# A change to a kernel

A Trainium2 kernel in Tile. Each change is traced through the code before it is run; then its result is given, and at the end why.

## The inputs

From the reference program:

~~~python
D_MODEL = 1024
BATCH = 1
SEQ = 1024
DEPTH = 1
NSA_HEADS = 8
NSA_KV_GROUPS = 2
NSA_HPG = NSA_HEADS // NSA_KV_GROUPS
NSA_HEAD_DIM = 64
N_NSA_BRANCH = 3
CMP_LEN = 32
CMP_STRIDE = 16
CMP_HIDDEN = 128
SLC_LEN = 64
SLC_TOPK = 16
WINDOW = 512
Q_BLOCK = 128
FORCE_SCORE = 1.0e4
GLA_HEADS = 4
GLA_DK = 64
GLA_DV = 128
GLA_GATE_RANK = 16
GLA_GATE_TAU = 16.0
GLA_CHUNK = 64
ROPE_THETA = 500000.0
ROPE_DIM = NSA_HEAD_DIM // 4
D_FF = (8 * D_MODEL + 3 * 256 - 1) // (3 * 256) * 256
EPS = 1e-6
NEG_INF = -1e30
NSA_Q_COLS = NSA_HEADS * NSA_HEAD_DIM
NSA_KV_COLS = N_NSA_BRANCH * 2 * NSA_KV_GROUPS * NSA_HEAD_DIM
NSA_GATE_COLS = NSA_HEADS * N_NSA_BRANCH
GLA_QK_COLS = GLA_HEADS * GLA_DK
GLA_V_COLS = GLA_HEADS * GLA_DV
MERGE_COLS = 2 * D_MODEL
IN_COLS = NSA_Q_COLS + NSA_KV_COLS + NSA_GATE_COLS + 2 * GLA_QK_COLS + 2 * GLA_V_COLS + GLA_GATE_RANK + MERGE_COLS
kernel_name = 'hybrid_nsa_gla_gated_merge_block'
_drawn_inputs = setup_inputs
def setup_inputs(seed: int = 0) -> dict:
    key = jax.random.key(seed)
    ks = jax.random.split(key, 20)
    L = DEPTH
    def nrm(k, shape, scale):
        return jax.random.normal(k, shape, jnp.float32) * scale
    flat_blk = CMP_LEN * NSA_HEAD_DIM
    return {
        'x': nrm(ks[0], (BATCH, SEQ, D_MODEL), 1.0),
        'norm_mix': 1.0 + nrm(ks[1], (L, D_MODEL), 0.02),
        'w_in': nrm(ks[2], (L, D_MODEL, IN_COLS), D_MODEL ** -0.5),
        'cmp_pe_k': nrm(ks[3], (L, CMP_LEN, NSA_HEAD_DIM), 0.1),
        'cmp_pe_v': nrm(ks[4], (L, CMP_LEN, NSA_HEAD_DIM), 0.1),
        'cmp_k_w1': nrm(ks[5], (L, flat_blk, CMP_HIDDEN), flat_blk ** -0.5),
        'cmp_k_w2': nrm(ks[6], (L, CMP_HIDDEN, NSA_HEAD_DIM), CMP_HIDDEN ** -0.5),
        'cmp_v_w1': nrm(ks[7], (L, flat_blk, CMP_HIDDEN), flat_blk ** -0.5),
        'cmp_v_w2': nrm(ks[8], (L, CMP_HIDDEN, NSA_HEAD_DIM), CMP_HIDDEN ** -0.5),
        'gla_gate_w2': nrm(ks[9], (L, GLA_GATE_RANK, GLA_QK_COLS), GLA_GATE_RANK ** -0.5),
        'gla_gate_b': nrm(ks[10], (L, GLA_QK_COLS), 0.1),
        'gla_norm': 1.0 + nrm(ks[11], (L, GLA_DV), 0.02),
        'w_up_nsa': nrm(ks[12], (L, NSA_Q_COLS, D_MODEL), NSA_Q_COLS ** -0.5),
        'w_up_gla': nrm(ks[13], (L, GLA_V_COLS, D_MODEL), GLA_V_COLS ** -0.5),
        'w_out': nrm(ks[14], (L, D_MODEL, D_MODEL), D_MODEL ** -0.5),
        'norm_ffn': 1.0 + nrm(ks[15], (L, D_MODEL), 0.02),
        'w_ffn_gate': nrm(ks[16], (L, D_MODEL, D_FF), D_MODEL ** -0.5),
        'w_ffn_up': nrm(ks[17], (L, D_MODEL, D_FF), D_MODEL ** -0.5),
        'w_ffn_down': nrm(ks[18], (L, D_FF, D_MODEL), D_FF ** -0.5),
        'norm_final': 1.0 + nrm(ks[19], (D_MODEL,), 0.02),
    }
def setup_inputs(seed=0):
    import zlib
    import numpy as np
    out = dict(_drawn_inputs(seed))
    spreads = {}
    factors = {'norm_mix': 3.578,
     'cmp_pe_k': 8.0,
     'cmp_pe_v': 20.92,
     'gla_gate_b': 3.536,
     'gla_norm': 7.603,
     'norm_ffn': 11.771,
     'norm_final': 8.021}
    for name, (base, spread) in spreads.items():
        noise = np.random.default_rng([zlib.crc32(name.encode()), seed]).standard_normal(out[name].shape)
        drawn = base * np.exp(spread * noise) if base else spread * noise
        out[name] = jnp.asarray(drawn.astype(out[name].dtype))
    for name, factor in factors.items():
        out[name] = (out[name] * factor).astype(out[name].dtype)
    return out
~~~

## The kernel

This version passes the check below. Parts that the changes do not touch are left out, as marked.

~~~python
from collections import deque
from contextlib import ExitStack
import numpy as np
import concourse.bass as bass
import concourse.tile as tile
from concourse import mybir
from concourse._compat import with_exitstack
F32 = mybir.dt.float32
F32R = mybir.dt.float32r
BF = mybir.dt.bfloat16
U8 = mybir.dt.uint8
AF = mybir.ActivationFunctionType
OP = mybir.AluOpType
AX = mybir.AxisListType.X
T, D, DFF = 1024, 1024, 2816
NK, NB, NF, NM = D // 128, T // 128, DFF // 128, D // 128
# ... lines 17 to 21 left out
EPS = 1e-6
NEG = -1e30
ROPE_THETA, ROPE_DIM = 500000.0, 16
NP, MH = NF // 2, NM // 2
# ... lines 26 to 31 left out
def constants():
    c = np.zeros((128, NCONST), np.float32)
    r = np.arange(128)[:, None]
    j = np.arange(128)[None, :]
    c[:, CI:CI + 128] = r == j
    c[:, CTRI:CTRI + 128] = (r <= j) / 16.0
    n = np.arange(64)[None, None, :]
    t = np.arange(NB)[None, :, None] * 128 + np.arange(128)[:, None, None]
    ok = (n * CSTRIDE + CLEN - 1 <= t) & (n < NCMP)
    c[:, CCMP:CCMP + 512] = np.where(ok, 0.0, NEG).reshape(128, 512)
    c[:, CMUL:CMUL + 64] = ok[:, 0]
    for i, h in enumerate(LEVELS):
        q = np.arange(64)[None, :]
        c[:, CLEV + 64 * i:CLEV + 64 * (i + 1)] = (r // (2 * h) == q // h) & (r % (2 * h) < h)
    late, edge = np.where(j <= r, 0.0, NEG), np.where(j > r, 0.0, NEG)
    c[:, CMS:CMS + 512] = halves(np.concatenate([np.zeros((128, 896)), late], 1))
    c[:, CMW:CMW + 320] = halves(np.concatenate([edge, np.zeros((128, 384)), late], 1))
    return c
def halves(m):
    bits = np.ascontiguousarray(m, np.float32).view(np.uint32) >> 16
    return (bits[:, 0::2] | (bits[:, 1::2] << 16)).astype(np.uint32).view(np.float32)
def rope_tables():
    half = ROPE_DIM // 2
    inv = np.float32(ROPE_THETA) ** (-np.arange(half, dtype=np.float32) / np.float32(half))
    ang = np.arange(T, dtype=np.float32)[:, None] * inv[None, :].astype(np.float32)
    cos, sin = np.cos(ang).T, np.sin(ang).T
    out = np.zeros((128, 2, T), np.float32)
# ... lines 59 to 65 left out
class Fill:
    def __init__(self):
        self.q, self.credit = deque(), 0.0
    def add(self, items):
# ... lines 70 to 90 left out
class Plan:
    def __init__(self, brs, fill, unit):
        self.fill, self.unit = fill, unit
        self.t, self.free = 0.0, dict(A=0.0, D=0.0, P=0.0)
# ... lines 95 to 117 left out
    def prepare(self):
        u = self.prep.popleft()[:2]
        self.unit(*u)
        t = self.on("D", self.t, 600.0)
# ... lines 122 to 135 left out
    def score(self):
# ... lines 137 to 144 left out
        self.s.pop(0)
        pf = self.p.pop(0) if b.br else 0.0
        m = n if b.br else 4
        t = self.on("D", max(self.t, pf), 65 * m + 1.041 * w * m)
# ... lines 149 to 151 left out
        t = self.on("D", t, 150.0)
        t = max(self.on("D", t, 130 + 0.52 * w if b.br else 330.0), self.on("A", t, 187 + 0.833 * w) if b.br and n == 2 else 0.0)
# ... lines 154 to 162 left out
    def turn(self):
# ... lines 164 to 166 left out
        self.tb.pop(0)
        t = self.on("A", self.t, 50 + 214.0 * n)
        t = self.on("D", t, 68 + 267.0 * n)
# ... lines 170 to 179 left out
    def value(self):
# ... lines 181 to 183 left out
        if last and b.br == 2 and b.j == 1:
            self.o = max(self.on("A", self.t, 478.0), self.on("D", self.t, 550.0)) + LAT
    def run(self):
        ops = dict(T=(self.turn_at, self.turn), S=(self.score_at, self.score), P=(self.value_at, self.value))
        while self.scores or self.turns or self.pend:
# ... lines 189 to 194 left out
            if self.fill.q and self.d <= self.t and nxt[0] > self.t + WAIT:
# ... lines 196 to 198 left out
                if said == "pause":
                    self.d = self.on("D", self.t, 670.0) + LAT
# ... lines 201 to 206 left out
def layer_kernel(ctx, tc, a, outT):
    nc = tc.nc
    V, S, P, PE, SP = nc.vector, nc.scalar, nc.gpsimd, nc.tensor, nc.sync
    cst = ctx.enter_context(tc.tile_pool(name="cst", bufs=1))
# ... lines 211 to 214 left out
    mcst = tc.alloc_tile_pool(name="mcst", bufs=1)
# ... lines 216 to 247 left out
    def mid(nm, dt=F32, shape=(512,)):
        return cur["pool"].tile([128, *shape], dt, name=nm, tag=cur["tag"], bufs=cur["bufs"])
    def small(nm, dt=F32, shape=(256,)):
        return sb.tile([128, *shape], dt, name=nm, tag="e", bufs=NSMALL)
    def tiny(nm, n, bufs=2):
# ... lines 253 to 255 left out
    def hs(hf):
        return slice(512 * hf, 512 * (hf + 1))
# ... lines 258 to 262 left out
    ones = cst.tile([128, 128], F32, name="ones")
    onesr = cst.tile([128, 128], F32R, name="onesr")
# ... lines 265 to 270 left out
    eps = cst.tile([128, 1], F32, name="eps")
# ... lines 272 to 285 left out
    def part(src, wh, wl, eng=None, wf=None, dma=SP.dma_start):
# ... lines 287 to 290 left out
        (eng or V).tensor_tensor(wl, wf, f(wh), OP.subtract)
# ... lines 292 to 296 left out
    def half_parts(wf, n):
# ... lines 298 to 301 left out
        P.tensor_tensor(tl, wf, f(th), OP.subtract)
# ... lines 303 to 306 left out
        PE.matmul(ps, wh, xh, start=first, stop=False)
        PE.matmul(ps, wh, xl, start=False, stop=False)
        PE.matmul(ps, wl, xh, start=False, stop=last)
    def dense(jobs, two=True, per=1, ready=None):
        w, out = dict(ready or {}), []
        todo = deque((n, o) for n, job in enumerate(jobs) for o in range(0, job[0].shape[1], 4) if (n, o) not in w)
        raw = deque()
        def fetch():
            if todo:
                n, o = todo.popleft()
# ... lines 317 to 339 left out
    def products(getw, bank, xh, xl, w0, evac, fine=False):
        st, out, n = {}, [], len(xh)
        def at(k, i):
            if k + i == 0:
                st["p"] = bank()
            wh, wl = getw(w0 + k)
            w, x = ((wh, xh[k]), (wh, xl[k]), (wl, xh[k]))[i]
            PE.matmul(st["p"], w, x, start=k + i == 0, stop=k == n - 1 and i == 2)
            if k == n - 1 and i == 2:
                evac(st["p"])
# ... lines 350 to 356 left out
    def rms_sums(parts, st):
        for i, blocks in enumerate(parts):
            for b, blk in enumerate(blocks):
                PE.matmul(st[:, b:b + 1], blk, ones[:, 0:1], start=i + b == 0,
                          stop=i == len(parts) - 1 and b == len(blocks) - 1)
    def rms_root(st, n, denom, r, tmp=None):
        v, q = [t[:, :n] for t in tmp or (tiny("nv", 32), tiny("nq", 32))]
        S.activation(q, st[:, :n], AF.Ln, scale=1.0 / denom, bias=eps)
        V.tensor_scalar(v, st[:, :n], -0.5 / denom, -0.5 * EPS, op0=OP.mult, op1=OP.add)
        S.activation(q, q, AF.Exp, scale=-0.5)
        V.tensor_mul(v, v, q)
        V.tensor_mul(v, v, q)
        V.scalar_tensor_tensor(r, v, 1.5, q, op0=OP.add, op1=OP.mult)
    def diagonals(r):
        n, part, out = r.shape[1], r, []
        for i in range(2):
            q = sb.tile([128, 4], F32R, name="rq", bufs=4)[:, :n]
            V.tensor_copy(q, part)
            dg = mid("dg", F32R, (4, 128))[:, :n, :]
            V.tensor_tensor(dg, ident[:, None, :].to_broadcast([128, n, 128]),
                            f(q)[:, :, None].to_broadcast([128, n, 128]), OP.mult)
# ... lines 378 to 382 left out
    def spread(dg, ps):
        for i, t in enumerate(dg):
            PE.matmul(ps, onesr, t, start=i == 0, stop=i == 1)
# ... lines 386 to 390 left out
    def log_sigmoid(out, z, before=None):
# ... lines 392 to 394 left out
        S.activation(out, out, AF.Exp, scale=-1.0)
        S.activation(out, out, AF.Ln, bias=1.0)
        V.scalar_tensor_tensor(out, z, 0.0, out, op0=OP.min, op1=OP.subtract)
    S.dma_start(gains, a["gains"])
    V.memset(ones, 1.0)
    V.memset(eps, EPS)
    V.tensor_copy(onesr, ones)
    V.tensor_scalar(meanr, ones, -1.0 / GDV, None, op0=OP.mult)
# ... lines 403 to 409 left out
    rbc = cst.tile([128, 1024], F32, name="rbc")
# ... lines 411 to 414 left out
    for k in range(NK):
        if k % 2 == 0:
            wh2, wl2 = big("w0h", F32R, (2, 512)), big("w0l", F32R, (2, 512))
        xf, wf = big("xf"), mid("ws")[:, :384]
        th, tl = row("hh", F32R), row("hl", F32R)
        wh, wl = wh2[:, k % 2, :384], wl2[:, k % 2, :384]
        with tc.high_priority():
            load(xf[:, hs(0)], a["xT"][:, k, hs(0)])
            load(wf, a["w_s"][:, k, :])
            load(xf[:, hs(1)], a["xT"][:, k, hs(1)])
            for hf in range(2):
                x, hi = xf[:, hs(hf)], th[:, hs(hf)]
                S.activation(hi, x, AF.Copy, scale=gains[:, 0, k:k + 1])
# ... lines 428 to 431 left out
                V.scalar_tensor_tensor(tl[:, hs(hf)], x, gains[:, 0, k:k + 1], f(hi), op0=OP.mult, op1=OP.subtract)
                if hf == 0:
                    if k < 2:
                        V.tensor_tensor(wl, wf, f(wh), OP.subtract)
                    else:
                        tc.keep_in_program_order(P.tensor_tensor(wl, wf, f(wh), OP.subtract))
# ... lines 438 to 440 left out
        S.activation(ssq if k == 0 else xf, xf, AF.Square)
# ... lines 442 to 449 left out
    hhf = [[t[:, hs(hf)] for t in hh] for hf in range(2)]
    hlf = [[t[:, hs(hf)] for t in hl] for hf in range(2)]
    qg = [big(f"qg{i}", shape=(2, 512)) for i in range(2)]
    kg = [big(f"kg{i}", shape=(2, 512)) for i in range(2)]
    def scaled(dst, ps, hf, s=None):
        if s is None:
            V.tensor_mul(dst, ps, rbc[:, hs(hf)])
        else:
            V.scalar_tensor_tensor(dst, ps, s, rbc[:, hs(hf)], op0=OP.mult, op1=OP.mult)
# ... lines 459 to 464 left out
        for hf in range(2):
# ... lines 466 to 474 left out
    for hf in range(2):
        tc.keep_in_program_order(S.activation(ssh[:, hs(hf)], ssq[:, hs(hf)], AF.Copy))
        V.tensor_tensor(ssl[:, hs(hf)], ssq[:, hs(hf)], f(ssh[:, hs(hf)]), OP.subtract)
    def first_roots():
        for h, sp in enumerate((ps_o(), ps_d())):
            PE.matmul(sp, onesr, ssh[:, hs(h)], start=True, stop=False)
            PE.matmul(sp, onesr, ssl[:, hs(h)], start=False, stop=True)
            rms_root(sp, 512, float(D), rbc[:, hs(h)], [mid("nv"), mid("nq")])
# ... lines 483 to 485 left out
    def root_turned():
        load(rtd, rbc[0:1, :])
# ... lines 488 to 500 left out
    def compress_job(kv):
# ... lines 502 to 510 left out
        def evac(p, hf):
            if hf == 0:
                d["s"] = [big("kst") for _ in range(NG)]
            for g in range(NG):
                r = slice(64 * g, 64 * g + 64)
                t, bc = d["s"][g], rbc[r, hs(hf)]
                V.tensor_mul(t[0:64, hs(hf)], p[r, :], bc)
# ... lines 518 to 521 left out
            if hf == 0:
                b = d["b"] = mid("pb")[:, :128]
                V.tensor_scalar(b, d["w1"][0][:, 0, :], d["pe"][:, 0:1], None, op0=OP.mult)
                for j in range(1, 16):
                    V.scalar_tensor_tensor(b, d["w1"][j // 8][:, j % 8, :], d["pe"][:, j:j + 1], b,
                                           op0=OP.mult, op1=OP.add)
        def hidden(g):
            def fn():
# ... lines 530 to 535 left out
                if g == 1:
                    for h in range(NG):
                        PE.matmul(d["ph"][0:63, bs(h)], ones[:, 0:63], d["b"], start=False, stop=h == NG - 1)
                    x, sg = d["h"], d["e"] = small("hx"), small("hs")
                    V.tensor_copy(x[0:63], d["ph"][0:63, :256])
                    log_sigmoid(sg[0:63], x[0:63])
                    S.activation(sg[0:63], sg[0:63], AF.Exp)
# ... lines 543 to 552 left out
        def second():
# ... lines 554 to 563 left out
            for g in range(NG):
                src = ps[0:64, 64 * g:64 * (g + 1)]
                for o, v in enumerate(vc[g]):
                    r = slice(64 * o, 64 * o + 64)
                    tc.keep_in_program_order(V.tensor_scalar(v, ident, 0.0, None, op0=OP.mult))
                    S.activation(v[r, 0:64], src, AF.Copy)
                    V.tensor_tensor(v[r, 64:128], src, f(v[r, 0:64]), OP.subtract)
# ... lines 571 to 575 left out
    def key_job(br):
        def evac(p, hf):
            if hf == 0:
                ks[br] = [big(f"ks{br}{g}", F32R) for g in range(NG)]
            rc, rs = mid("rc"), mid("rs")
            SP.dma_start(rc, a["rope"][:, 0, hs(hf)])
            SP.dma_start(rs, a["rope"][:, 1, hs(hf)])
            kt, sw = mid("krt"), mid("ksw")
# ... lines 584 to 588 left out
            for g in range(NG):
                r, o = slice(64 * g, 64 * g + 64), slice(64 - 64 * g, 128 - 64 * g)
                k = ks[br][g]
                S.activation(k[r, hs(hf)], kt[r, :], AF.Copy)
                V.tensor_tensor(k[o, hs(hf)], kt[r, :], f(k[r, hs(hf)]), OP.subtract)
        return a["w_t"][6 + br], proj(evac)
    def token_weights(src, ncol, per):
        parts, t = [], {}
        def load(k):
# ... lines 598 to 601 left out
            part(src[:, k, :], wh, wl, wf=mid("wt") if ncol > NA else None)
            parts.append((wh, wl))
        return [(0.0, lambda k=k: [load(k), load(k + 1)]) for k in range(0, NK, 2)], parts
    def token_proj(parts, ncol, evac, after={}):
# ... lines 606 to 619 left out
    fill.add(work[:7] + [(900.0, first_roots), (0.0, load_consts), (0.0, fetches[0])] + work[7:20] + [(0.0, root_turned)] + work[20:48] + h0 + [(0.0, fetches[1])] + work[48:59] + t0
# ... lines 621 to 625 left out
    def evac_a(ps, b, rt):
        V.tensor_scalar(gz[:, b, :], ps[:, 256:280], rt, None, op0=OP.mult)
        V.tensor_scalar(lr[:, b, :], ps[:, 280:296], rt, None, op0=OP.mult)
        hi, lo = vs[b // 2][:, b % 2, :, :64], vs[b // 2][:, b % 2, :, 64:]
        src = ps[:, :256].rearrange("p (a d) -> p a d", a=4)
        S.activation(hi, src, AF.Copy, scale=rt)
        V.scalar_tensor_tensor(lo, src, rt, f(hi), op0=OP.mult, op1=OP.subtract)
    vgd = dr.tile([NB, 128, 512], F32, name="vgd")
    def evac_b(ps, b, rt):
        t = mid("vt")
        S.activation(t, ps, AF.Copy, scale=rt)
# ... lines 637 to 648 left out
    def decay(p):
        z = mid("z")
        lsg[p] = mid("lsg", shape=(2, 256))
# ... lines 652 to 656 left out
    st = [[mcst.tile([128, 256], F32, name=f"st{i}{j}") for j in range(2)] for i in range(2)]
    for i in range(2):
        for j in range(2):
            P.memset(st[i][j], 0.0)
# ... lines 661 to 666 left out
    def gla_prep(c):
# ... lines 668 to 675 left out
        d["v"] = mid("vc")
# ... lines 677 to 685 left out
        for g, n in ((0, 4), (1, NLV - 4)):
            for i in range(4 * g, 4 * g + n):
                h = LEVELS[i]
                v = lv(cum, h)
                P.tensor_tensor(lv(xx[g][:, i - 4 * g], h), v,
                                v[:, :, :, h - 1:h].to_broadcast([128, 2, 64 // h, 2 * h]), OP.subtract)
            S.activation(xx[g][:, :n], xx[g][:, :n], AF.Abs)
            S.activation(xx[g][:, :n], xx[g][:, :n], AF.Exp, scale=-1.0)
            for i in range(4 * g, 4 * g + n):
# ... lines 695 to 700 left out
                P.tensor_tensor(x[:, :, :, :h], x[:, :, :, :h], lv(d["k"], h)[:, :, :, :h], OP.mult)
        if c < NB - 1:
            kd = d["kd"] = small("kd", shape=(2, 128))
            ls = d["ls"] = tiny("ls", 2)
            for j in range(2):
                S.activation(kd[:, j, :], cum[:, j, :], AF.Exp, scale=-1.0, bias=cum[:, j, 127:128])
            S.activation(ls, cum[:, :, 127], AF.Exp)
            V.tensor_mul(kd, kd, d["k"])
        if c:
            S.activation(cum, cum, AF.Exp)
            V.tensor_mul(cum, cum, d["q"])
        d["at"] = mid("at", shape=(2, 2, 128))
# ... lines 713 to 730 left out
    def gla_out(c):
        d = CH[c]
        po = ps_d()
        for hd in range(GH):
            j, o = hd // 2, hd % 2
            if c:
                PE.matmul(po[:, bs(hd)], st[c % 2][j][:, bs(o)], d["cum"][:, j, :], start=True, stop=False)
            PE.matmul(po[:, bs(hd)], d["v"][:, bs(hd)], d["at"][:, j, o, :], start=not c, stop=True)
        ot = mid("ot", shape=(GH, 128))
# ... lines 740 to 750 left out
    def gla_state(c):
# ... lines 752 to 756 left out
        for j in range(2):
            for o in range(2):
                r = slice(64 * o, 64 * o + 64)
                V.scalar_tensor_tensor(st[(c + 1) % 2][j][r, bs(o)], st[c % 2][j][r, bs(o)], d["ls"][r, j:j + 1],
                                       ps[r, 256 * j + 128 * o:256 * j + 128 * (o + 1)], op0=OP.mult, op1=OP.add)
    after = {2: [lambda: turn_rank(0)], 3: [lambda: decay(0)], 4: [lambda: turn_rank(1)],
             5: [lambda: decay(1), lambda: gla_prep(0)]}
    token_proj(wa, NA, evac_a, after)
    gate = gz
    S.activation(gate, gz, AF.Exp, scale=-1.0)
    V.tensor_scalar(gate, gate, 1.0, None, op0=OP.add)
# ... lines 768 to 797 left out
    def gate_job(j, bank=ps_m, fine=False):
        def evac(p, hf):
            t = mid("zt")
            V.tensor_mul(t, p, rbc[:, hs(hf)])
            SP.dma_start(zd[j, :, hs(hf)], t)
# ... lines 803 to 806 left out
    fill.add(dense([query_job(0, 0), query_job(0, 1)] + [gate_job(j) for j in range(NGATE)]))
# ... lines 808 to 813 left out
    def r_job(h):
        def evac(p, hf):
            t, e = TZ[h, hf][:, 1, :], mid("ze")
            V.tensor_mul(t, p, rbc[:, hs(hf)])
            log_sigmoid(e, t)
            S.activation(e, e, AF.Exp)
            P.tensor_tensor(t, t, e, OP.mult)
            gated_in.add((h, hf))
        return a["w_t"][12 + h], proj(evac)
    def squares(h, hf):
        tz, sq = prob("tz", shape=(2, 512)), mid("sq")
        TZ[h, hf] = tz
        SP.dma_start(tz[:, 0, :], obd[:, h, hs(hf)])
        qh, ql = mid("qh", F32R), mid("ql", F32R)
        S.activation(sq, tz[:, 0, :], AF.Square)
        S.activation(qh, sq, AF.Copy)
        P.tensor_tensor(ql, sq, f(qh), OP.subtract)
        return tz, qh, ql
    fill.add(dense([r_job(0), r_job(1), r_job(2), query_job(1, 0), r_job(3), query_job(1, 1)]))
    pieces = [(h, hf) for h in range(GH) for hf in range(2)]
    ahead = [squares(*pieces[0])]
    for n, (h, hf) in enumerate(pieces):
        if n + 1 < len(pieces):
            ahead.append(squares(*pieces[n + 1]))
        while (h, hf) not in gated_in:
            fill.run(648)
        fill.run(2600)
        tz, *parts = ahead.pop(0)
# ... lines 842 to 844 left out
        nv, nq = mid("nv"), mid("nq")
        S.activation(nq, ps, AF.Ln, scale=-1.0, bias=eps)
        S.activation(nq, nq, AF.Exp, scale=-0.5)
        S.activation(nv, nq, AF.Square, scale=float(np.sqrt(0.5)))
        V.scalar_tensor_tensor(nv, ps, EPS, nv, op0=OP.subtract, op1=OP.mult)
        V.scalar_tensor_tensor(nq, nv, 1.5, nq, op0=OP.add, op1=OP.mult)
        t = tz[:, 0, :]
        V.scalar_tensor_tensor(t, t, ggain, nq, op0=OP.mult, op1=OP.mult)
        V.tensor_mul(t, t, tz[:, 1, :])
        SP.dma_start(ob2[:, h, hs(hf)], t)
# ... lines 855 to 868 left out
    fill.add(gates[:LATE])
# ... lines 870 to 872 left out
    def unit(g, i):
# ... lines 874 to 886 left out
        qq = mid("qq", shape=(2, 2, 128))
# ... lines 888 to 894 left out
        P.tensor_tensor(both[:, :, 1], qq, f(both[:, :, 0]), OP.subtract)
        d["gt"] = gate[:, i, 12 * g:12 * g + 12].rearrange("p (h b) -> p b h", b=3)
    class Branch:
# ... lines 898 to 911 left out
        def cmp_scores(self):
# ... lines 913 to 922 left out
            for h in range(4):
                S.activation(p[:, h, :], s[:, h, :], AF.Exp, bias=nm[:, h:h + 1], accum_out=z[:, h:h + 1])
# ... lines 925 to 937 left out
        def masked(self, p, s, w, nm):
            m = masks[1] if self.br == 2 and self.i >= 4 else masks[0][:, 1024 - w:]
            V.tensor_tensor_reduce(out=p, in0=s, in1=m, scale=-1.0, scalar=3.0e38, op0=OP.add, op1=OP.min, accum_out=nm)
        def weigh(self, pars, ps, z):
# ... lines 942 to 944 left out
            for i, par in reversed(list(enumerate(pars))):
                p, ri, gi = ps[i], r[:, i:i + 1], UN[self.g, self.i]["gt"][:, self.br, h + i:h + i + 1]
                self.p[par] = p
                if par:
                    V.tensor_mul(ri, ri, gi)
                    S.activation(p, p, AF.Copy, scale=ri)
                else:
                    V.tensor_scalar(p, p, ri, gi, op0=OP.mult, op1=OP.mult)
        def pair_scores(self):
# ... lines 954 to 961 left out
            for par in range(2):
                S.activation(p[:, par, :], p[:, par, :], AF.Exp, scale=-1.0, bias=nm[:, par:par + 1],
                             accum_out=z[:, par:par + 1])
            self.weigh((0, 1), [p[:, 0, :], p[:, 1, :]], z)
        def head_scores(self, par):
# ... lines 967 to 973 left out
            S.activation(p, p, AF.Exp, scale=-1.0, bias=nm, accum_out=z)
# ... lines 975 to 980 left out
        def turned(self, pt, c):
            th, tl = mid("pth", F32R), mid("ptl", F32R)
            S.activation(th[:, :c], pt[:, :c], AF.Copy)
            V.tensor_tensor(tl[:, :c], pt[:, :c], f(th[:, :c]), OP.subtract)
# ... lines 985 to 1015 left out
        def finish(self):
# ... lines 1017 to 1021 left out
            fo, end = mid("fo"), (g, i) == units[-1]
            S.activation(fo[0:64, :], po[64:128, :], AF.Copy)
            if not end:
                t = mid("fp")
                tc.keep_in_program_order(V.tensor_copy(t[0:64, :], po[0:64, :]))
                po = t
            for par in range(2):
                (V if end else P).tensor_tensor(
                    oa[g][hf][64 * par:64 * par + 64, :, bs(i % 4)],
                    po[0:64, :].rearrange("p (j r q) -> p j r q", j=2, r=2)[:, :, par, :],
                    fo[0:64, :].rearrange("p (j r q) -> p j r q", j=2, r=2)[:, :, par, :], OP.add)
# ... lines 1033 to 1036 left out
    def up_job(m):
        def make(getw):
            def evac(p, hf):
                t = mid("zt")
                S.activation(t, p, AF.Copy)
                SP.dma_start(ud[m, :, hs(hf)], t)
            out = []
            for hf in range(2):
                out += products(getw, ps_fill, [t[:, hs(hf)] for t in obh], [t[:, hs(hf)] for t in obl], 0,
# ... lines 1046 to 1049 left out
    fill.add([(0.0, lambda hf=hf: load_ob(hf, 0)) for hf in range(2)])
    def load_ob(hf, hp):
        for h in (2 * hp, 2 * hp + 1):
# ... lines 1053 to 1055 left out
            th, tl, t = obh[h][:, hs(hf)], obl[h][:, hs(hf)], row("obf", shape=(512,)) if hp else mid("obf")
            SP.dma_start(t, ob2[:, h, hs(hf)])
            S.activation(th, t, AF.Copy)
            P.tensor_tensor(tl, t, f(th), OP.subtract)
# ... lines 1060 to 1063 left out
        fill.add(ups[:n] + [(0.0, lambda: early.update({(0, o): half_weights(a["w_up"][0], o) for o in (0, 4)}))] + ups[n:])
        return "load"
    fill.add(gates[LATE:] + [(0.0, lambda hf=hf: load_ob(hf, 1)) for hf in range(2)])
# ... lines 1067 to 1069 left out
    for g in range(NG):
        for j in range(2):
            th, tl = big("oah", F32R), big("oal", F32R)
            for hf in range(2):
                if g:
                    S.activation(th[:, hs(hf)], oa[g][hf][:, j, :], AF.Copy)
                else:
                    P.tensor_copy(th[:, hs(hf)], oa[g][hf][:, j, :])
                (V if g else P).tensor_tensor(tl[:, hs(hf)], oa[g][hf][:, j, :], f(th[:, hs(hf)]), OP.subtract)
# ... lines 1079 to 1082 left out
    def fetch():
        if halves:
            m, hf = halves.popleft()
            t = big("zz", shape=(2, 512))
            SP.dma_start(t, zd.rearrange("(a m) p t -> m p a t", a=2)[m][:, :, hs(hf)])
# ... lines 1088 to 1098 left out
    def let_merged():
        if merged:
            m, hf = merged.pop()
            r = raw[m]
            if hf == 0:
                t = mg[m] = row("mg", F32R, (2, 512))
                tc.keep_in_program_order(S.activation(t[:, 0, :], r[:, 0, :], AF.Copy))
                V.tensor_tensor(t[:, 1, :], r[:, 0, :], f(t[:, 0, :]), OP.subtract)
            elif m < MH:
                V.tensor_sub(r[:, 0, :], r[:, 1, :], r[:, 0, :])
    def merge_job(m):
        def make(getw):
            out, ps = [], {}
            for hf in range(2):
                def keep_ps(p, hf=hf):
                    ps[hf] = p
                def evac(p, hf=hf):
                    zz, u = fetched.pop((m, hf))
# ... lines 1117 to 1122 left out
                    if m in UP:
                        P.tensor_tensor(zb, u[:, hs(hf)], zb, OP.mult)
# ... lines 1125 to 1131 left out
                if m not in UP:
                    out += products(getw, ps_m, [t[:, hs(hf)] for t in obh], [t[:, hs(hf)] for t in obl], 0, keep_ps)
                out += products(getw, ps_m, [t[:, hs(hf)] for t in oah], [t[:, hs(hf)] for t in oal], 0 if m in UP else 4, evac)
# ... lines 1135 to 1140 left out
    def prep_first(i):
        wh = wpool.tile([128, 512], F32R, name="wh", bufs=3)
        wl = wpool.tile([128, 512], F32R, name="wl", bufs=3)
        wf = first_wf.pop(i)
        S.activation(wh, wf, AF.Copy)
        P.tensor_tensor(wl, wf, f(wh), OP.subtract)
# ... lines 1147 to 1150 left out
    fill.add(work)
# ... lines 1152 to 1154 left out
    fa = tc.alloc_tile_pool(name="fa", bufs=1, reuse_waits="tile")
    cur.update(pool=fa, tag="t", bufs=23)
# ... lines 1157 to 1159 left out
    def load_x(m, hf):
        t = XN[m, hf] = mid("xn")
        SP.dma_start(t, a["xT"][:, m, hs(hf)])
    def split(src, th, tl, eng):
        S.activation(th, src, AF.Copy)
        eng.tensor_tensor(tl, src, f(th), OP.subtract)
    def two_parts(t):
        h, l = mid("sqh", F32R), mid("sql", F32R)
        tc.keep_in_program_order(S.activation(h, t, AF.Copy))
        tc.keep_in_program_order(P.tensor_tensor(l, t, f(h), OP.subtract))
        return h, l
    def total(st, parts, r):
        for i, t in enumerate(parts):
            PE.matmul(st, onesr, t, start=i == 0, stop=i == 1)
        rms_root(st, 512, float(D), r, [mid("nv"), mid("nq")])
    XB = {}
    class Pair:
# ... lines 1177 to 1179 left out
        def loads(self):
            self.raw = {}
            def one(i, o):
                t = self.raw[f"{i + 1}{o + 1}"] = fa.tile([128, 512], F32, name="wr", tag="wr", bufs=NWR)
# ... lines 1184 to 1188 left out
        def sums(self, nm):
            r = self.raw
            if nm not in r:
                x, y = dict(S1=("21", "22"), S2=("S1", "11"), S3=("21", "11"), S4=("12", "S2"))[nm]
                x, y = self.sums(x), self.sums(y)
                t = r[nm] = fa.tile([128, 512], F32, name="ws", tag="ws", bufs=4)
                V.tensor_tensor(t, x, y, OP.add if nm == "S1" else OP.subtract)
            return r[nm]
        def prep(self, step, eng=P):
            t = self.sums(step[0])
# ... lines 1199 to 1202 left out
        def product(self, nm, x, bank, first, after):
            wh, wl = self.w.pop(nm)
# ... lines 1205 to 1212 left out
        def copy(self, nm, bank):
            t = self.s[nm] = mid("sc")
            S.activation(t, self.ps[bank], AF.Copy)
            let_go()
        def after(self, what):
            s, ps = self.s, self.ps
            if what == "21":
                let_go()
            if what.startswith("copy"):
                self.copy(what[4], what[5])
            if what == "11":
                V.tensor_add(s["1"], ps.pop("B"), s["1"])
                self.done(self.p, "11", s.pop("1"), None)
            elif what == "copy3A":
                P.tensor_tensor(s["3"], s["3"], s.pop("5"), OP.add)
                self.done(self.p, "22", s.pop("3"), None)
            elif what == "12":
                V.tensor_add(s["2"], ps.pop("C"), s["2"])
                self.done(self.p, "12", s.pop("2"), None)
            elif what == "21":
                self.done(self.p, "21", None, ps.pop("A"))
    SEVEN = (("11", "11", "A", True, "copy1A"), ("12", "21", "B", True, "11"), ("S2", "T2", "A", False, "copy2A"),
# ... lines 1235 to 1241 stand in the diff
    def gated(p, blk, t, ps):
        if waiting is not None:
            waiting.append((gated, p, blk, t, ps))
            return
        if t is None:
            t = mid("g")
            V.tensor_mul(t, ps, columns(blk))
        else:
            V.tensor_mul(t, t, columns(blk))
        G[p, blk] = t
        held.append((t, columns(blk)))
    held = deque()
    def let_go():
        while held:
            t, c = held.popleft()
            tc.keep_in_program_order(S.activation(t, t, AF.Silu))
            tc.keep_in_program_order(P.tensor_tensor(t, t, c, OP.mult))
    def raised(p, blk, t, ps):
        if waiting is not None:
            waiting.append((raised, p, blk, t, ps))
            return
        let_go()
        g = G.pop((p, blk))
# ... lines 1265 to 1270 stand in the diff
            dma(d[dict([("11", 0), ("21", 1), ("22", 5)])[blk]], t)
        if "11" in U and "12" in U:
            t1 = U["T1"] = mid("t1")
            V.tensor_sub(t1, U["12"], U.pop("11"))
            dma(d[3], t1)
        if "22" in U and "T1" in U and "T2" not in U:
            t2 = U["T2"] = mid("t2")
            V.tensor_sub(t2, U["22"], U["T1"])
            dma(d[2], t2)
        if "22" in U and "12" in U:
            t3 = U.pop("12")
            P.tensor_tensor(t3, U.pop("22"), t3, OP.subtract)
            dma(d[4], t3)
        if "21" in U and "T2" in U:
# ... lines 1285 to 1295 stand in the diff
    class Out:
        N = (("11", "11", "A"), ("12", "21", "B"), ("S2", "T2", "A"), ("S1", "T1", "B"), ("S3", "T3", "A"),
             ("S4", "22", "B"), ("22", "T4", "A"))
        TO = ("11", "11", "12", "22", "22", "12", "21")
        def __init__(self):
            self.raw, self.w, self.x, self.ps = {}, {}, {}, {}
            for k in range(MH):
                self.x["11", k], self.x["21", k] = mg[k], mg[MH + k]
                self.raw_x(k)
        def raw_x(self, k):
            self.x["T1", k, "r"], self.x["T3", k, "r"] = raw[k][:, 0, :], raw[k][:, 1, :]
            self.x["T4", k, "r"], self.x["22", k, "r"] = raw[MH + k][:, 0, :], raw[MH + k][:, 1, :]
        def load(self, nm, m):
            t = self.raw[nm, m] = fa.tile([128, 512], F32, name="wr", tag="wr", bufs=NWR)
            i, o = int(nm[0]) - 1, int(nm[1]) - 1
            SP.dma_start(t, a["w_out"][MH * i + m][:, 4 * o:4 * o + 4, :].rearrange("p a b -> p (a b)"))
        def sums(self, m, late):
            r = self.raw
            if late == 0:
                t = r["S1", m] = r.pop(("22", m))
                V.tensor_add(t, t, r["21", m])
                t = r["S2", m] = fa.tile([128, 512], F32, name="ws", tag="ws", bufs=4)
                V.tensor_sub(t, r["S1", m], r["11", m])
            elif late == 1:
                t = r["S3", m] = r.pop(("21", m))
                V.tensor_sub(t, r.pop(("11", m)), t)
            else:
                t = r["S4", m] = r.pop(("12", m))
                V.tensor_sub(t, t, r.pop(("S2", m)))
        def prep(self, i):
            nm, m = self.N[i // MH][0], i % MH
            if i in first_w:
                self.w[i] = first_w.pop(i)
# ... lines 1329 to 1331 left out
            split(first_wf.pop(i) if i in first_wf else self.raw[nm, m] if i < 3 * MH else self.raw.pop((nm, m)), wh, wl, P)
            self.w[i] = wh, wl
        def product(self, i):
# ... lines 1335 to 1340 left out
            wh, wl = self.w.pop(i)
# ... lines 1342 to 1351 left out
        def sub_t2(self, k):
            t = self.x["T2", k, "r"] = mid("t2")
            V.tensor_sub(t, self.x["22", k, "r"], self.x["T1", k, "r"])
        def sub_t3(self, k):
            V.tensor_sub(self.x["T3", k, "r"], self.x["22", k, "r"], self.x["T3", k, "r"])
        def sub_t4(self, k):
            V.tensor_sub(self.x["T4", k, "r"], self.x["T4", k, "r"], self.x["T2", k, "r"])
        def block(self, nm, k, eng):
            t = self.x[nm, k] = fa.tile([128, 2, 512], F32R, name="xo", **XTAG[nm])
            split(self.x[nm, k, "r"], t[:, 0, :], t[:, 1, :], eng)
    XTAG = dict(T2=dict(tag="xT3", bufs=MH), T1=dict(tag="xb", bufs=8), T3=dict(tag="xb", bufs=8),
                **{"22": dict(tag="xT3", bufs=MH)}, T4=dict(tag="xb", bufs=8))
    def kept_sum(m, hf):
        t = XN[m, hf]
        sq = mid("sacc")
        S.dma_start(x1d[hf][m], t)
        S.activation(sq, t, AF.Square)
        SQ[m, hf] = sq
    SQ = {}
    def add_sum(m, hf):
        sq = SQ.pop((m, hf))
# ... lines 1373 to 1376 left out
    def gained(m, hf):
        t = XN[m, hf]
        S.activation(t, t, AF.Copy, scale=gains[:, 1, m:m + 1])
    FROM = {"11": (1, 1), "21": (0, 1), "22": (0, 0), "12": (1, 0)}
    def raw_row(nm, k):
        h, hf = FROM[nm]
        return XN[MH * h + k, hf]
    def ffn_block(nm, k, src, eng):
        if nm in ("T1", "T3"):
            b = fa.tile([128, 2, 512], F32R, name="xt", tag="xb", bufs=8)
        elif nm == "T4":
            b = fa.tile([128, 2, 512], F32R, name="xt", tag="xT3", bufs=MH)
        else:
            b = row("xt", F32R, (2, 512))
        XB[nm, k] = b
        split(raw_row(src, k), b[:, 0, :], b[:, 1, :], eng)
    def ffn_sub(nm, k):
        g = gains[:, 1, MH + k:MH + k + 1]
        r11, r12, r21, r22 = [raw_row(n, k) for n in ("11", "12", "21", "22")]
        if nm == "T1":
            V.scalar_tensor_tensor(r11, r12, g, r11, op0=OP.mult, op1=OP.subtract)
        elif nm == "T3":
            V.scalar_tensor_tensor(r12, r12, g, r22, op0=OP.mult, op1=OP.subtract)
        elif nm == "T2":
            V.tensor_sub(r22, r22, r11)
# ... lines 1402 to 1415 stand in the diff
        late, waiting = waiting, None
        for fn, *args in late:
            fn(*args)
    NOUT, JOBS = 7 * MH, {}
    def do(i, fn, *args):
        JOBS.setdefault(i, []).append((fn, args))
    O = Out()
    for k in range(MH):
        for n in range(7):
            do(MH * n + k + 1, O.plus, MH * n + k)
        do(k // 2, O.sub_t2, k)
        do(2 + k, O.sub_t3, k)
        do(2 + k, O.block, "T2", k, P)
        do((0, 2, 7, 8)[k], O.block, "T1", k, V)
        do(8 + k, O.block, "T3", k, P)
        do(13 + k, O.sub_t4, k)
        do(13 + k, O.block, "22", k, V)
        do(17 + k, O.block, "T4", k, P)
        do((3, 4, 7, 8)[k], O.sums, k, 0)
        do((5, 6, 9, 10)[k], O.sums, k, 1)
        do((8, 9, 11, 12)[k], O.sums, k, 2)
        for nm, at in (("22", 5), ("11", 17), ("21", 21)):
            h, hf = FROM[nm]
            m = MH * h + k
            do(at + k + 1, kept_sum, m, hf)
            do(at + k + 2, add_sum, m, hf)
            do(at + k + 3, gained, m, hf)
        do(12 + k, ffn_block, "22", k, "22", P)
        do(21 + k, ffn_block, "11", k, "11", V)
        do(25 + k, ffn_block, "21", k, "21", P)
        do(26 + k, kept_sum, MH + k, 0)
# ... lines 1447 to 1465 stand in the diff
    LD += [(nm, m) for m in range(MH) for nm in ("21", "22")]
    for n, x in enumerate(LD):
        do(-1 if n < 5 else (n - 5) // 2, O.load, *x)
    for m in range(MH):
        do(4 + m, load_x, m, 1)
        do(8 + m, load_x, MH + m, 1)
        do(12 + m, load_x, MH + m, 0)
        do(16 + m, O.load, "22", m)
    parts_of = [(q, i, o) for q in pairs[:EARLY] for i, o in ((0, 0), (0, 1))]
    first = [q.loads() for q in pairs[:EARLY]]
    for n, fn in enumerate([first[q][j] for j0 in (0, 2) for q in range(EARLY) for j in (j0, j0 + 1)]):
        do(20 + n, fn)
    for _ in range(EARLY):
        loads.popleft()
    def prepare(i):
        if i < NOUT:
            O.prep(i)
        elif i < NOUT + len(todo):
            q, s = todo[i - NOUT]
# ... lines 1485 to 1490 stand in the diff
    order = ExitStack()
    order.enter_context(tc.manual_schedule(engines={mybir.EngineType.DVE}))
    jobs(-1)
    for i in range(2):
        prepare(i)
    for i in range(NOUT + len(todo)):
        if i == NOUT + 7 * EARLY:
            order.close()
        if i == NOUT - 2 + 2 * EARLY:
            loads.popleft().load()
        if i < NOUT:
            O.product(i)
        else:
# ... lines 1504 to 1509 stand in the diff
    rows.release()
    fb = tc.alloc_tile_pool(name="fb", bufs=1, side="right", reuse_waits="tile")
    x1, wd, split_w = {}, {}, {}
    begun_sums = {}
# ... lines 1514 to 1521 stand in the diff
        xv = x1[blk, mp][:, c]
        V.tensor_add(xv, xv, ps[:, c])
    def square(blk, mp, n, add=True, c=slice(0, 512)):
        sq = mid("sq")
        S.activation(sq[:, c], x1[blk, mp][:, c], AF.Square)
        if add and sums[n]:
            V.tensor_add(sums[n][0], sums[n][0], sq)
        else:
            sums[n].append(sq)
    def store(blk, mp, hf, c=slice(0, 512), late=False):
        m = mp + (MH if blk[0] == "2" else 0)
        xv, at = x1[blk, mp][:, c], slice(512 * hf + c.start, 512 * hf + c.stop)
        ins = V.scalar_tensor_tensor(xv, xv, gains[:, 2, m:m + 1], rbc[:, at], op0=OP.mult, op1=OP.mult)
        if late:
            tc.keep_in_program_order(ins)
        (S if c.start and mp % 2 else SP).dma_start(outT[:, m, 512 - 1024 * hf + at.start:512 - 1024 * hf + at.stop], xv)
    room = fb.tile([128, 512], F32, name="wd", tag="wd21", bufs=NP)
    def load_wd(nm, p):
# ... lines 1540 to 1543 left out
    def load_x1(blk, mp):
        t = x1[blk, mp] = mid("x1")
        m, hf = mp + (MH if blk[0] == "2" else 0), int(blk[1]) - 1
        SP.dma_start(t, x1d[1 - hf][m])
    def weight(n, p):
        if n == 0 and p < 3:
            t = fa.tile([128, 512], F32, name="wr", tag="wr", bufs=NWR)
# ... lines 1551 to 1553 left out
        if n in (1, 4):
            w12 = fa.tile([128, 512], F32, name="wr", tag="wr", bufs=NWR)
# ... lines 1556 to 1562 left out
        if n == 4:
            s3 = wd.pop(("21", p))
# ... lines 1565 to 1571 left out
        wh, wl = split_w[p] = [fb.tile([128, 512], F32R, name="wd", tag="wd" + nm, bufs=NP) for nm in ("21", "11")]
        split(weight(6, p), wh, wl, eng)
    kept = {}
    def operands(n, p, h=None):
        if h == 1:
            return *split_w[p], *[t[:, H[1]] for t in kept[p]]
        ar = fa.tile([128, 512], F32, name="ar", tag="wr", bufs=NWR)
        SP.dma_start(ar, actd[p][n])
        nm, tag, bufs = ("xk", "xT3", MH) if h == 0 and p < ALL + MH else ("xb", "xb", 8)
        x = fa.tile([128, 2, 512], F32R, name=nm, tag=tag, bufs=bufs)
        xh, xl = x[:, 0, :], x[:, 1, :]
        if h is None:
            wh = wpool.tile([128, 512], F32R, name="wh", bufs=3)
            wl = wpool.tile([128, 512], F32R, name="wl", bufs=3)
            split(weight(n, p), wh, wl, P)
        else:
            if p not in split_w:
                both_halves(p, P)
            wh, wl = split_w[p]
# ... lines 1591 to 1598 stand in the diff
        S.activation(h, t, AF.Copy)
        P.tensor_tensor(l, t, f(h), OP.subtract)
        sums[1][:] = [h, l]
    def roots(n, c=slice(0, 512)):
        w = c.stop - c.start
        begun = (n, c.start) in begun_sums
        st = begun_sums.pop((n, c.start)) if begun else ps_m()[:, :w]
        for i, t in list(enumerate(sums[n]))[begun:]:
            PE.matmul(st, minusr if n else minus, t[:, c], start=i == 0, stop=i == len(sums[n]) - 1)
        v, q = [fa.tile([128, 512], F32, name="nv", tag="ws", bufs=4)[:, :w] for _ in range(2)]
        S.activation(q, st, AF.Ln, scale=-1.0 / D, bias=eps)
        S.activation(q, q, AF.Exp, scale=-0.5)
        S.activation(v, q, AF.Square, scale=float(np.sqrt(0.5 / D)))
        V.scalar_tensor_tensor(v, st, D * EPS, v, op0=OP.subtract, op1=OP.mult)
        V.scalar_tensor_tensor(rbc[:, 512 * n + c.start:512 * n + c.stop], v, 1.5, q, op0=OP.add, op1=OP.mult)
    ALL = 4
    BANK = "ABABABA"
    OUT = ("11", "11", "12", "22", "22", "12", "21")
    todo = [(n, p) for n in range(7) for p in range(NP if n < 6 else ALL)]
    todo += [(6, p, h) for h in range(2) for p in range(ALL, NP)]
    ready, ps = deque(), {}
    at = {}
    def when(i, fn, *args):
        at.setdefault(i, []).append(lambda: fn(*args))
# ... lines 1623 to 1630 left out
    def finish_half(i, h):
# ... lines 1632 to 1635 left out
        when(i + 2, sums[0].__delitem__, slice(1, None))
# ... lines 1637 to 1639 left out
    with tc.manual_schedule(engines={mybir.EngineType.SP}):
        for i in range(3):
            ready.append(operands(*todo[i]))
# ... lines 1643 to 1646 left out
        for i, (n, p, *h) in enumerate(todo):
# ... lines 1648 to 1653 left out
            for _ in range(2 if n == 6 and p in (2, 3) and not h else 1):
                if asked < len(todo):
                    ready.append(operands(*todo[asked]))
# ... lines 1657 to 1662 left out
            for fn in at.pop(i, ()):
# ... lines 1664 to 1688 left out
    fa.release()
    fb.release()
    wpool.release()
def layout(inp):
    g = {k: np.asarray(v) for k, v in inp.items()}
    w = g["w_in"][0]
    cuts = np.cumsum([0, 512, 768, 24, 256, 256, 512, 16, 512, 2048])
    q, kv, gn, qg, kg, vg, lr, r, gm = [w[:, cuts[i]:cuts[i + 1]] for i in range(9)]
    kvb = [kv[:, 128 * i:128 * (i + 1)] for i in range(6)]
    def ktile(m, c=128):
        k, n = m.shape
        return np.ascontiguousarray(m.reshape(k // 128, 128, n // c, c).transpose(2, 1, 0, 3))
    def cols(v):
        return np.ascontiguousarray(v.reshape(NK, 128).T)
    o = {}
    o["xT"] = np.ascontiguousarray(g["x"][0].T.reshape(NK, 128, T).transpose(1, 0, 2))
    o["gains"] = np.ascontiguousarray(np.stack(
        [cols(g["norm_mix"][0]), cols(g["norm_ffn"][0]), cols(g["norm_final"])], 1))
    o["gla_norm"] = np.ascontiguousarray(g["gla_norm"][0][:, None])
    o["w_t"] = ktile(np.concatenate([qg, kg, kvb[0], kvb[1], kvb[2], kvb[4], q, r, gm], 1))
    o["w_s"] = ktile(np.concatenate([qg, kg[:, :128]], 1), 384)[0]
    o["w_a"] = ktile(np.concatenate([kvb[3], kvb[5], gn, lr], 1), NA)[0]
    o["w_b"] = ktile(vg, 512)[0]
    o["gla_w2b"] = np.concatenate([g["gla_gate_w2"][0], g["gla_gate_b"][0][None, :]], 0)
    o["cmp_w1"] = np.stack([g[k][0].reshape(16, 128, 128).transpose(1, 0, 2) for k in ("cmp_k_w1", "cmp_v_w1")])
    o["cmp_w2"] = np.stack([np.concatenate([g[k][0]] * 2, 1) for k in ("cmp_k_w2", "cmp_v_w2")])
    o["cmp_pe"] = np.stack([g[k][0].reshape(16, 128).T for k in ("cmp_pe_k", "cmp_pe_v")])
    o["w_up"] = np.concatenate([ktile(g["w_up_gla"][0]), ktile(g["w_up_nsa"][0])], 2)
# ... lines 1717 to 1719 left out
    o["w_down"] = np.ascontiguousarray(g["w_ffn_down"][0].reshape(NP, 2, 128, 2, 512).transpose(0, 1, 3, 2, 4))
    o["consts"] = constants()
    o["rope"] = rope_tables()
    return {k: np.ascontiguousarray(v) for k, v in o.items()}
def kernel(**inputs):
# ... lines 1725 to 1735 left out
    return np.ascontiguousarray(y.transpose(2, 1, 0).reshape(1, T, D))
~~~

## The check

Each version is built for the chip and then run in the instruction-level simulator with its race detector on. The run must end, and the outputs must be finite and agree with the reference within bounds. A version can fail by a data race, a semaphore race, a deadlock, NaN or inf, wrong values, a read of memory that it has not written, or a refusal by the build. The simulator fills memory that was never written with NaN and refuses most reads of bytes that still belong to an earlier tile. Tile gives a tile its slot at its first write; tiles of one tag take their slots in the order in which the code first writes them, while other ready work may be reordered; a deadlock over slots is found when the kernel is built. The race detector takes semaphore waits and drains, with what follows from them, as order. Queue order serves between TensorE's matmuls and transposes, except in the row-tile case below; on another engine it does not order a compute instruction's write after an earlier compute instruction's read, whatever the distance. It also counts as data races, when nothing orders them, two engines on one PSUM bank and 32-partition quadrant, reads included; two matmuls from different row tiles of one tiling mode into one bank and quadrant; and two Pool instructions in which different Q7 cores both read or both write the same 16 partitions, the cores being counted from each operand's start partition. A wait on an engine's compute instruction covers its earlier compute instructions. Most reads of SBUF or PSUM bytes last written under another tensor's name are refused, padding included.

## Change 1, to the kernel above

~~~diff
--- before.py
+++ after.py
@@ -1235,7 +1235,7 @@
              ("S1", "T1", "C", True, "copy5C"), ("S3", "T3", "A", False, "copy3A"), ("S4", "22", "C", False, "12"),
              ("22", "T4", "A", False, "21"))
     actd = [[dr.tile([128, 512], F32, name="actd") for _ in range(7)] for _ in range(NP)]
-    G, U = {}, {}
+    G, US2 = {}, {}
     def columns(blk):
         return rbc[:, hs(int(blk[1]) - 1)]
     waiting = None
@@ -1265,6 +1265,7 @@
         if t is None:
             t = g
         V.tensor_mul(t, g, t if ps is None else ps)
+        U = US2.setdefault(p, {})
         U[blk] = t
         d, dma = actd[p], (S if p == NP - 1 else SP).dma_start
         if blk in ("11", "21", "22"):
@@ -1285,11 +1286,11 @@
             t4 = mid("t4")
             P.tensor_tensor(t4, U.pop("21"), U["T2"], OP.subtract)
             dma(d[6], t4)
-            U.clear()
+            US2.pop(p)
     pairs = []
     for p in range(NP):
         pairs += [Pair(a["w_gate"], p, gated), Pair(a["w_upf"], p, raised)]
-    EARLY = 3
+    EARLY = 4
     todo = [(q, s) for q in pairs[:EARLY] for s in SEVEN[:2]]
     todo += [(q, s) for q in pairs[:EARLY] for s in SEVEN[2:]] + [(q, s) for q in pairs[EARLY:] for s in SEVEN]
     loads = deque(pairs)
@@ -1402,14 +1403,23 @@
         else:
             V.tensor_sub(r21, r21, r22)
     half_sums, roots_at = {}, {}
+    minus = fa.tile([128, 128], F32, name="minus", tag="minus", bufs=1)
+    minusr = fa.tile([128, 128], F32R, name="minusr", tag="minusr", bufs=1)
+    V.tensor_scalar(minus, ones, -1.0, None, op0=OP.mult)
+    V.tensor_copy(minusr, minus)
     def sum_parts(hf):
         half_sums[hf] = two_parts(sacc[hf])
     def sum_total(hf):
         roots_at[hf] = ps_m()
         for i, t in enumerate(half_sums.pop(hf)):
-            PE.matmul(roots_at[hf], onesr, t, start=i == 0, stop=i == 1)
+            PE.matmul(roots_at[hf], minusr, t, start=i == 0, stop=i == 1)
     def sum_root(hf):
-        rms_root(roots_at.pop(hf), 512, float(D), rbc[:, hs(1 - hf)], [mid("nv"), mid("nq")])
+        st, v, q = roots_at.pop(hf), mid("nv"), mid("nq")
+        S.activation(q, st, AF.Ln, scale=-1.0 / D, bias=eps)
+        S.activation(q, q, AF.Exp, scale=-0.5)
+        S.activation(v, q, AF.Square, scale=float(np.sqrt(0.5 / D)))
+        V.scalar_tensor_tensor(v, st, D * EPS, v, op0=OP.subtract, op1=OP.mult)
+        V.scalar_tensor_tensor(rbc[:, hs(1 - hf)], v, 1.5, q, op0=OP.add, op1=OP.mult)
     waiting = []
     def let_in():
         nonlocal waiting
@@ -1447,19 +1457,19 @@
         do(26 + k, ffn_sub, "T1", k)
         do(27 + k, add_sum, MH + k, 0)
         do(28 + k, ffn_sub, "T3", k)
-        do(28 + k, ffn_sub, "T2", k)
-        do(29 + k, ffn_block, "T2", k, "22", P)
-        do(31 + k, ffn_block, "T1", k, "11", V)
-        do(32 + k, ffn_block, "T3", k, "12", P)
-        do(32 + k, ffn_sub, "T4", k)
-        do(34 + k, ffn_block, "T4", k, "21", V)
+        do(29 + k, ffn_sub, "T2", k)
+        do(30 + k, ffn_block, "T2", k, "22", P)
+        do(32 + k, ffn_block, "T1", k, "11", V)
+        do(34 + k, ffn_block, "T3", k, "12", P)
+        do(33 + k, ffn_sub, "T4", k)
+        do(36 + k, ffn_block, "T4", k, "21", V)
     do(27, sum_parts, 1)
-    do(29, sum_total, 1)
-    do(30, sum_root, 1)
+    do(28, sum_total, 1)
+    do(29, sum_root, 1)
     do(31, sum_parts, 0)
     do(32, sum_total, 0)
     do(33, sum_root, 0)
-    do(34, let_in)
+    do(35, let_in)
     for m in range(MH):
         do(-1, load_x, m, 0)
     LD = [("11", m) for m in range(3, MH)] + [("12", m) for m in range(MH)] + [("11", m) for m in range(3)]
@@ -1485,6 +1495,11 @@
             if s is SEVEN[0] and i > NOUT + 2 * EARLY and loads:
                 loads.popleft().load()
             q.prep(s, P)
+    def add_ahead(i):
+        if NOUT <= i < NOUT + len(todo):
+            q, s = todo[i - NOUT]
+            if s[0][0] == "S":
+                q.sums(s[0])
     def jobs(i):
         for fn, args in JOBS.pop(i, ()):
             fn(*args)
@@ -1504,6 +1519,8 @@
             q, s = todo[i - NOUT]
             q.product(*s)
         prepare(i + 2)
+        if i < NOUT + 7 * EARLY:
+            add_ahead(i + 4)
         if NOUT <= i < NOUT + len(todo) - 1:
             q.after(s[4])
         jobs(i)
@@ -1514,8 +1531,6 @@
     def first_sum(c):
         st = begun_sums[0, c.start] = ps_m()[:, :c.stop - c.start]
         PE.matmul(st, minus, sums[0][0][:, c], start=True, stop=False)
-    minus = fa.tile([128, 128], F32, name="minus", tag="minus", bufs=1)
-    V.tensor_scalar(minus, ones, -1.0, None, op0=OP.mult)
     sums = [[], []]
     H = [slice(0, 320), slice(320, 512)]
     def plus(blk, mp, ps, c=slice(0, 512)):
@@ -1591,8 +1606,6 @@
             kept[p] = xh, xl
         split(ar, xh, xl, V)
         return (wh, wl, xh, xl) if h is None else (wh, wl, xh[:, H[0]], xl[:, H[0]])
-    minusr = fa.tile([128, 128], F32R, name="minusr", tag="minusr", bufs=1)
-    V.tensor_copy(minusr, minus)
     def second_parts():
         t = sums[1][0]
         h, l = [fa.tile([128, 512], F32R, name="sqh", tag="ws", bufs=4) for _ in range(2)]
~~~

### Trace

1. The diff in order.
- `G, US2 = {}, {}`, `U = US2.setdefault(p, {})` and `US2.pop(p)`: Python bookkeeping of the t-tag tiles in `raised`, now per `p`.
- `EARLY = 4`: four pairs run their first two products before the rest. It touches `wr` and `t` slots, PSUM banks and DMA order.
- `minus`, `minusr` move up, in `fa`, 512 B per partition each.
- `sum_total` uses `minusr`; `sum_root` is rewritten in place of `rms_root`.
- The T2, T1, T3 and T4 jobs, `sum_total(1)`, `sum_root(1)` and `let_in` get new numbers.
- `add_ahead(i + 4)` forms S sums early, tag `ws`, 4 slots.
- The two old definitions go.

2. Numbering. NOUT = 28 and MH = 4. Indices 28..35 are "11","12" of pairs 0..3. Pair 0 then has S2, S1, S3, S4, 22 at 36..40, pair 1 at 41..45, pair 2 at 46..50, pair 3 at 51..55; pair 4 starts at 56. The manual DVE order closes at i = 56. In one iteration the order is product, `prepare(i + 2)`, `add_ahead(i + 4)`, `after`, `jobs(i)`.

3. Does one `U` per p keep the right tiles? At `let_in` the deferred list is gated(0), raised(0), gated(1), raised(1), all "11". A single dict would have let p = 1 replace `U["11"]` of p = 0 before T1 of p = 0 was formed. `US2.setdefault(p, {})` separates them. `U` is local, and T4 is formed only once "21" is present, the last block, so the pop discards nothing still needed.

4. Does `let_in` at 35 catch everything? Pair 3's "12" is product 35; `q.after(s[4])` precedes `jobs(i)`, so its `raised` entry is already in the list. It reads `rbc[:, hs(0)]`, written by `sum_root(1)` at 29. "12" blocks read `hs(1)`, written at 33. Both writers are earlier.

5. Root arithmetic. With `minusr` = -1, `st` = -sum. Ln gets `scale=-1.0 / D, bias=eps`, giving ln(mean + eps); q = (mean + eps)^-0.5. Square with sqrt(0.5/D) gives 0.5 q²/D; `(st - D*EPS) * v` = -0.5 (mean + eps) q²; `(v + 1.5) * q` is the same Newton step as `rms_root`. -1 is exact in float32r. Both matmul operands are F32R, and the vector instruction has one PSUM input, which the Trainium skill's PSUM page allows (two would be the trouble).

6. First reads of `minus` and `minusr`. `V.tensor_scalar(minus, ones, ...)` and `V.tensor_copy(minusr, minus)` write both whole, before the loop. `sum_total` at 28 is the first reader, and `first_sum` and `roots` come later. `ones` is in `cst` and is still live. The same two tags existed in `fa` before; the total with `rows` cannot be formed from the printed lines.

7. T job order.
- T3 (28+k) reads r22 before T2 (29+k) overwrites it.
- Block T2 (30+k) precedes sub T4 (33+k), which only reads r22.
- Blocks T2 end at 33, before product 36; T1 end at 35, before 37; T3 end at 37, before 38; T4 end at 39, before 40.

The k = 3 cases for T3 and T4 land in the iteration just before their product, which is enough. Slots: `xb` takes T1 and T3, eight in all, over the tiles of Out products that end by 27. `xT3` takes four T4 over the "22" tiles of products 20..23.

8. Do the `t` slots, 23, run out under a fixed DVE order? XN holds 16 until the blocks release them. At 27: 16, two `sacc`, `sqh`, `sql`, one square, 21. At 28: 16, `sacc[0]`, two parts, `sc` of pair 0, one square, 21; a square is added by `add_sum` before the next `kept_sum` in list order. At 29: 16, `sacc[0]`, `sc`, square, `nv`, `nq`, 21. At 30: about 20, then T2 blocks free r22. At 31: 14 + 1 + 2 + 2 = 19. At 32: three `sc`, 14, two parts, 19. At 34 four `sc` are held, but XN has fallen to about 10. Later, pair results and U tiles stay around a dozen. `add_sum` is partly unseen; the margin of two stands on the visible tiles.

9. `ws` with `add_ahead`. Pair 0: S1 and S2 at iteration 32, S3 at 34, S4 at 35. Pair 1 needs two slots at 37: S1 of pair 0 was split by `prepare(37)` at 35; S2 was split at 34 and read by S4 at 35. S3 of pair 1 at 39 follows S3's split at 36; S4 at 40 follows the split at 37. Last: `add_ahead(58)` at 54 makes pair 4's S1 and S2, when pair 3's splits (through `prepare(54)` at 52) are all earlier. Out's S2 tiles end by job 12. Every release lies earlier in the code than the write that wants it.

10. `wr`: can the loads deadlock? NWR is in a left-out line, but Out bounds it. Its loads hold four "11", four "12", then 21 and 22 for m = 0 and m = 1 before DVE reaches S3 of m = 0, the first to free a slot (job 5, after S1 of m = 1 at job 4). So NWR is at least 12. Now the early loads: eight "11"/"12" at 20..27, pair 0's rest at 28 and 29, pair 1's at 30 and 31: 12. This takes the inner order of `loads()` as the "11","12" tiles first; those lines are partly left out.

11. Pair 2's rest (32, 33) needs two slots, freed by S3 of pair 0 at iteration 34. Pair 4's four loads come at i = 34 (28 - 2 + 8), ahead of pair 3's last two at 34 and 35, an inverted order. With 12 slots they take 12 of pair 0 (iteration 35), 22 of pair 0 (split at 38), and 11, 21 of pair 1 (39). Pair 3's two then take pair 1's 12 and 22 (40, 43). Their reader is `add_ahead(51)` at 47. No freeing step depends on pair 3 or 4, so the inversion costs delay only. The `actd` stores behind on SP hold `t` tiles, which have room by then.

12. PSUM. Four A accumulators now stay open from 34 to 40, with C from 37 and a B or a root bank passing: five or six banks. The bank allocators are left out. Out itself keeps `A` open for four m (0..27) and uses `B` for S1 and S4 over four m (12..23), which points to eight banks in rotation. Each A is a separate tile, so one group's start does not clear another's bits; the Trainium skill's PSUM page limits that clearing to one bank.

13. DVE order against TensorE. The add at iteration 29 waits for product 29, whose blocks come from jobs up to 28. `sum_root(1)` at 29 waits for `sum_total(1)` at 28, fed by parts at 27. No vector instruction waits for a later one.

14. Weighing. No step found a fault. The riskiest change is the early holding of slots: four `sc`, four A banks, and pair 4's loads ahead of pair 3's. It is closed on the printed lines by `add_ahead` freeing pair 0 from iteration 34 and by XN blocks emptying `t` from 30. What remains is the unseen bank count and space. The forecast is a pass, with deadlock as the likeliest alternative.

Verdict before the run: it passes the check (chance of passing: 80 in 100).

### Result

The version passed the check.

## Why change 1 passed

A near version produced NaN or inf:

~~~text
NonfiniteError: actd_9117 has 65536 nan elements, 100%
~~~

From that version to this one:

~~~diff
--- before.py
+++ after.py
@@ -1236,5 +1236,5 @@
              ("22", "T4", "A", False, "21"))
     actd = [[dr.tile([128, 512], F32, name="actd") for _ in range(7)] for _ in range(NP)]
-    G, U = {}, {}
+    G, US2 = {}, {}
     def columns(blk):
         return rbc[:, hs(int(blk[1]) - 1)]
@@ -1266,4 +1266,5 @@
             t = g
         V.tensor_mul(t, g, t if ps is None else ps)
+        U = US2.setdefault(p, {})
         U[blk] = t
         d, dma = actd[p], (S if p == NP - 1 else SP).dma_start
@@ -1286,5 +1287,5 @@
             P.tensor_tensor(t4, U.pop("21"), U["T2"], OP.subtract)
             dma(d[6], t4)
-            U.clear()
+            US2.pop(p)
     pairs = []
     for p in range(NP):
~~~

The weakest place was the bookkeeping in `raised` once `EARLY = 4` lets two up-projection pairs finish block "11" before any finishes "21". `US2.setdefault(p, {})` and `US2.pop(p)` keep each `p` apart.

The near version has one `U`. At `let_in`, `raised` runs for `p` = 0 and then 1, both with "11", and `U[blk] = t` drops the first tile. Then `p` = 0 pops the tile of `p` = 1 for its T1, and `U.clear()` empties the dict. When `p` = 1 reaches "12", `"11" in U` is false, so T1, T2 and T4 are never formed. `actd[1][3]`, `actd[1][2]` and `actd[1][6]` get no store, yet `SP.dma_start(ar, actd[p][n])` reads them.

The check fills unwritten memory with NaN; 128 × 512 is the message's 65536, 100%. Which tile `actd_9117` is, the message does not say; `actd[1][2]` is likely, being the earliest of the three in `todo`. The T1 of `p` = 0 would also be wrong.

The kernel before had the single `U` safely: with `EARLY = 3` only pair 1 of the early pairs is a `raised` pair, so blocks of two `p` never mixed. The rule comes from the code and the stated check.

On a chip. No chip run of this version is shown, and a pass in the simulator leaves that open.

The trace in hindsight. Step 3 decided it: it found that a single dict "would have let p = 1 replace `U["11"]` of p = 0" and closed it with `setdefault`. It did not go on to the stores that would be missing.

Step 4 holds: of pair 3's `raised` entry it says "It reads `rbc[:, hs(0)]`", and it does so through `let_go()`, which multiplies the tile that `gated` put in `held` by its `columns(blk)`.

Step 8 is false where it says "then T2 blocks free r22", and step 14 repeats it with "from 30". `ffn_sub` for T4 at 33+k still reads `r22`, as step 7 says, so the first XN tile is freed by the T1 block at 32. The 14 at 31 and 32 should be 16, which makes both counts 21, still within the 23 slots.

Steps 10, 11 and 12 rested on left-out lines (`NWR`, the order inside `loads()`, the bank allocators), step 8 on the unseen part of `add_sum`. The pass settles space, slots and banks.

To carry over. When a change lets more work items start before the first one ends, check each Python dict keyed only by block name for items that now interleave: a lost entry can skip a store whose DRAM tile is still read later.
